# A change to a kernel

A Trainium2 kernel in raw Bass. Each change is traced through the code before it is run; then its result is given, and at the end why.

## The inputs

From the reference program:

~~~python
D_MODEL = 1024
BATCH = 1
SEQ = 2048
DEPTH = 1
DEC_BATCH = 1
DEC_SEQ = 32
PAST_LEN = 2048
CHUNK = 64
CONV_DIM = D_MODEL // 2
CONV_W = 3
N_HEADS = 8
HEAD_DIM = 64
ATT_DIM = N_HEADS * HEAD_DIM
QBLOCK = 128
FORGET_BIAS = 2.0
LN_EPS = 1e-5
ALPHA = (2.0 * DEPTH) ** 0.25
BETA = (8.0 * DEPTH) ** -0.25
IN_COLS = 4 * CONV_DIM + 3 * ATT_DIM + N_HEADS + ATT_DIM + 2 * D_MODEL
kernel_name = "hybrid_shortconv_fox_stream_step"
_drawn_inputs = setup_inputs
def setup_inputs(seed: int = 0) -> dict:
    key = jax.random.key(seed)
    ks = jax.random.split(key, 18)
    n = jax.random.normal
    f32 = jnp.float32
    return {
        "x_prompt": n(ks[0], (BATCH, SEQ, D_MODEL), f32),
        "x_sample": n(ks[1], (DEC_BATCH, DEC_SEQ, D_MODEL), f32),
        "cache_k": n(ks[2], (DEPTH, DEC_BATCH, PAST_LEN, N_HEADS, HEAD_DIM), f32),
        "cache_v": n(ks[3], (DEPTH, DEC_BATCH, PAST_LEN, N_HEADS, HEAD_DIM), f32),
        "cache_logf": jax.nn.log_sigmoid(FORGET_BIAS + n(ks[4], (DEPTH, DEC_BATCH, PAST_LEN, N_HEADS), f32)),
        "state_conv": n(ks[5], (DEPTH, DEC_BATCH, CONV_W - 1, CONV_DIM), f32),
        "ln_in_g": 1.0 + 0.02 * n(ks[6], (D_MODEL,), f32),
        "ln_in_b": 0.02 * n(ks[7], (D_MODEL,), f32),
        "w_in": n(ks[8], (DEPTH, D_MODEL, IN_COLS), f32) * D_MODEL ** -0.5,
        "b_f": FORGET_BIAS + 0.1 * n(ks[9], (DEPTH, N_HEADS), f32),
        "conv_w": n(ks[10], (DEPTH, CONV_W, CONV_DIM), f32) * CONV_W ** -0.5,
        "w_proj_a": n(ks[11], (DEPTH, CONV_DIM, D_MODEL), f32) * (CONV_DIM ** -0.5 * BETA),
        "w_proj_b": n(ks[12], (DEPTH, ATT_DIM, D_MODEL), f32) * (ATT_DIM ** -0.5 * BETA),
        "w_out": n(ks[13], (DEPTH, D_MODEL, D_MODEL), f32) * (D_MODEL ** -0.5 * BETA),
        "ln_g": 1.0 + 0.02 * n(ks[14], (DEPTH, D_MODEL), f32),
        "ln_b": 0.02 * n(ks[15], (DEPTH, D_MODEL), f32),
    }
def setup_inputs(seed=0):
    import zlib
    import numpy as np
    out = dict(_drawn_inputs(seed))
    spreads = {}
    factors = {'cache_k': 6.839,
     'cache_v': 5.028,
     'cache_logf': 8.0,
     'state_conv': 4.178,
     'ln_g': 2.875,
     'ln_b': 2.865}
    for name, (base, spread) in spreads.items():
        noise = np.random.default_rng([zlib.crc32(name.encode()), seed]).standard_normal(out[name].shape)
        drawn = base * np.exp(spread * noise) if base else spread * noise
        out[name] = __import__('jax').numpy.asarray(drawn.astype(out[name].dtype))
    for name, factor in factors.items():
        out[name] = (out[name] * factor).astype(out[name].dtype)
    return out
~~~

## The kernel

This version passes the check below. Parts that the changes do not touch are left out, as marked.

~~~python
from contextlib import ExitStack
import concourse.bass as bass
from concourse import mybir
F32 = mybir.dt.float32
F32R = mybir.dt.float32r
BF16 = mybir.dt.bfloat16
ALU = mybir.AluOpType
ACT = mybir.ActivationFunctionType
AX_X = mybir.AxisListType.X
P = 128
D = 1024
KT = D // P
SEQ = 2048
DEC = 32
PAST = 2048
T = SEQ + DEC
# ... lines 17 to 20 left out
H = 8
HD = 64
ATT = H * HD
CONV = 512
CW = 3
NB = SEQ // P
QW = 512
NQ = SEQ // QW
# ... lines 29 to 36 left out
HK = KT // 2
# ... lines 38 to 52 left out
def build(nc, x_prompt, x_sample, cache_k, cache_v, cache_logf, state_conv, ln_in, w_tiles, w_f, b_f,
# ... lines 54 to 63 left out
    s = dict(
# ... lines 65 to 69 left out
        ybh=dram("yb_hi", (ATT, T)), ybl=dram("yb_lo", (ATT, T)),
# ... lines 71 to 73 left out
    g_out = [nc.alloc_semaphore(name=f"g_out{i}") for i in range(2)]
# ... lines 75 to 81 left out
def tools(nc, ctx, held, tag):
    def sb(name, shape, dt=F32):
        return ctx.enter_context(nc.sbuf_tensor(f"{tag}_{name}", shape, dt))
    def pb(name, shape=(P, 512), dt=F32):
        return ctx.enter_context(nc.psum_tensor(f"{tag}_{name}", list(shape), dt))
    def sem(name):
        held.append(nc.alloc_semaphore(name=f"{tag}_{name}"))
# ... lines 89 to 99 left out
    sb, me = Place(nc, "at"), Stage()
# ... lines 101 to 141 left out
        for what, before in (("k", 2), ("v", 1)):
# ... lines 143 to 159 left out
def front(nc, held, s, g_out, lead, x_prompt, x_sample, ln_in, w_tiles, w_f, b_f, conv_w, cache_logf, state_conv, ident, causal,
          k_prompt, v_prompt, logf_prompt, conv_prompt, k_sample, v_sample, logf_sample, conv_sample):
    with ExitStack() as ctx:
        _, pb, sem = tools(nc, ctx, held, "fr")
        sb = Place(nc, "fr")
# ... lines 165 to 184 left out
        small = sb("small", [P, 64], 53008)
# ... lines 186 to 198 left out
        power, bias, last_c = small[:, 34:35], small[0:H, 35:36], small[0:H, 36:37]
# ... lines 200 to 233 left out
        f_done, zl_done, z_done, soft, logf_done, summed, fhi_done, flo_done, lr_out, ck_out = (
            sem(x) for x in ("f_done", "zl", "z_done", "soft", "logf", "summed", "fhi", "flo", "lr_out",
# ... lines 236 to 298 left out
        def _(sp):
# ... lines 300 to 344 left out
            def split_out(i, n, hi, lo):
                tok, w = tokens(i)
                sp.wait_ge(ol_done, n + 1)
                for to, of in ((hi, oh), (lo, ol)):
                    sp.dma_start(s[to][channels(i), tok], of[:, n % 2, 0:w].bitcast(F32)).then_inc(oh_out[n % 2], 16)
# ... lines 350 to 370 left out
            def load_lead():
                sp.wait_ge(x_lo, x_before(NG))
                sp.wait_ge(ol_done, 4 * 9 + 2)
                for to, of in ((km0, s["kh"]), (qm0, s["qh"])):
                    sp.dma_start(to[0:HD, :].bitcast(F32), of[0:HD, 0:SEQ]).then_inc(lead_in, 16)
# ... lines 376 to 381 left out
            def load_lead_main(n):
                sp.wait_ge(*ck_all)
                to, of = ((ks0[0:HD], s["kh"]), (qs0[0:HD], s["ql"]), (ks0[HD:P], s["kl"]), (qs0[HD:P], s["qh"]))[n]
                sp.dma_start(to.bitcast(F32), of[0:HD, 0:SEQ]).then_inc(lead.main_in, 16)
# ... lines 386 to 397 left out
            def load_lead_next():
                sp.wait_ge(lead_ones, 7)
                rows = slice(HD, 2 * HD)
                for to, of in ((km1[0:HD, :], s["kh"][rows, 0:SEQ]), (qm1[0:HD, :], s["qh"][rows, 0:SEQ]),
                               (km1[HD:HD + 2, :], s["ck"][:, 1:2, 0:SEQ].rearrange("a h t -> a (h t)"))):
                    sp.dma_start(to.bitcast(F32), of).then_inc(lead.max_in1, 16)
# ... lines 404 to 411 left out
            sp.dma_start(bias[:, :], b_f).then_inc(wf_in, 16)
# ... lines 413 to 421 left out
            for i in range(NSETS + 2):
# ... lines 423 to 478 left out
                if i % PER == 4 and i < NSETS:
                    sp.wait_ge(flo_done, g + 1)
                    n = GT if g < NG - 1 else LAST_PROMPT
                    for x, of in enumerate((fz, fe)):
                        sp.dma_start(s["ck"][x, :, g * GT:g * GT + n], of[:, 0:n]).then_inc(ck_out, 16)
# ... lines 484 to 500 left out
                if i == 2 * PER + 14:
                    sp.wait_ge(past_lo, 2)
                    for x, of in enumerate(past_h):
                        at = SEQ + x * PAST // 2
                        sp.dma_start(s["ck"][0, :, at:at + PAST // 2], of[:, :]).then_inc(ck_out, 16)
                    sp.dma_start(s["ck"][1, :, SEQ:SEQ + PAST], past_c[:, :]).then_inc(ck_out, 16)
                    for x, of in enumerate((fz, fe)):
                        sp.dma_start(s["ck"][x, :, SEQ + PAST:CKW], of[:, LAST_PROMPT:LAST_VALID]).then_inc(ck_out, 16)
# ... lines 509 to 709 left out
        def _(act):
# ... lines 711 to 740 left out
            def evict_norm(n):
# ... lines 742 to 744 left out
                for half in range(2):
                    u = uses["norm", n, half]
                    act.wait_ge(turned, u + 1)
                    for k in range(HK):
                        c = half * HK + k
                        last = act.activation(ht[:, c, at:at + rows], tb[u % 2][:, k * P:k * P + rows], ACT.Identity,
                                              bias=factors[:, 1, c:c + 1], scale=factors[:, 0, c:c + 1])
                    last.then_inc(t_read, 1)
            def evict_first(batch, c):
                at, w = batch * 3 * P, (3 * P, GT - 3 * P)[batch]
                act.wait_ge(turned, uses["first", batch, c] + 1)
                act.activation(ht[:, c, at:at + w], first_banks[batch][c][:, 0:w], ACT.Identity,
                               bias=factors[:, 1, c:c + 1], scale=factors[:, 0, c:c + 1]).then_inc(t_read, 1)
# ... lines 758 to 835 left out
            for i in range(1, NSETS + 2):
# ... lines 837 to 916 left out
                if live and i % PER == 4:
                    n = GT if g < NG - 1 else LAST_PROMPT
                    act.wait_ge(summed, g + 1)
# ... lines 920 to 944 left out
                if i == 2 * PER + 12:
                    act.wait_ge(summed, NG + 1)
# ... lines 947 to 958 left out
                if live and i % PER == 2:
# ... lines 960 to 964 left out
                    act.activation(fe, fe, ACT.Ln, bias=1.0).then_inc(soft, 1)
        @block.vector
        def _(dve):
            def stat(n):
# ... lines 969 to 976 left out
                dve.tensor_scalar(var[r, b:b + 1], mv[r, b, 1:2], EPS, None, ALU.add).then_inc(var_done, 1)
# ... lines 978 to 982 left out
            def sums_w(i):
# ... lines 984 to 986 left out
                dve.tensor_tensor(operand(i, 4), operand(i, 4), operand(i, 5), ALU.add).then_inc(w_sum, 1)
# ... lines 988 to 1030 left out
            def whole_max():
                dve.wait_ge(unit_read, NU)
                dve.tensor_reduce(row_max[:, :], piece_max[:, :, :], AX_X, ALU.max).then_inc(maxed, 1)
# ... lines 1034 to 1062 left out
            def taps(i):
                j, r, g = KINDS[i % PER][1], i // 6, i // PER
                L = GT if g < NG - 1 else GT + CW - 1
                for x in range(1, CW):
                    dve.wait_ge(conv_done, 3 * r + x)
                    dve.scalar_tensor_tensor(out=conv[:, 0:L], in0=U[:, x:x + L], scalar=cw[:, j, x:x + 1],
                                             in1=conv[:, 0:L], op0=ALU.mult, op1=ALU.add).then_inc(conv_done, 1)
# ... lines 1070 to 1091 left out
            def last_sum(g):
                dve.wait_ge(*x_ready(g, 2))
                dve.wait_ge(x_sum, 4 * g + 3)
                dve.tensor_tensor(upper[:, :, AH], upper[:, :, AH], tmp[1], ALU.subtract).then_inc(x_sum, 1)
            def second_sum(i):
# ... lines 1097 to 1099 left out
                dve.tensor_tensor(u2[:, :], bank_b[:, 0:CK], p1[:, :], ALU.add).then_inc(u2_done, 1)
            lower, upper = ht[:, 0:HK], ht[:, HK:KT]
# ... lines 1102 to 1113 left out
            dve.tensor_tensor(tmp[0], upper[:, :, BH], lower[:, :, BH], ALU.subtract).then_inc(x_sum, 1)
# ... lines 1115 to 1125 left out
            dve.tensor_tensor(tmp[1], upper[:, :, BH], lower[:, :, BH], ALU.subtract).then_inc(x_sum, 1)
# ... lines 1127 to 1145 left out
            for i in range(1, NSETS + 2):
# ... lines 1147 to 1151 left out
                if i == 2:
# ... lines 1153 to 1156 left out
                    dve.tensor_tensor(wf32[:, 0:HK, :], wf32[:, 0:HK, :], wf32[:, HK:KT, :], ALU.add).then_inc(wf_sum, 1)
# ... lines 1158 to 1171 left out
                if 1 < i <= NSETS:
                    dve.wait_ge(prod, done(i - 1, 6))
                    dve.wait_ge(c11_done, i)
                    dve.tensor_tensor(res[:, (i - 1) % 2, 0, BH], bank_c[:, 0:CK], u2[:, :], ALU.add).then_inc(c12_done, 1)
# ... lines 1176 to 1191 left out
                if live:
                    dve.wait_ge(prod, done(i, 3))
                    dve.wait_ge(c22_done, i)
                    dve.tensor_tensor(u3[:, :], bank_b[:, 0:CK], p1[:, :], ALU.add).then_inc(u3_done, 1)
# ... lines 1196 to 1205 left out
                if live:
# ... lines 1207 to 1209 left out
                    dve.tensor_tensor(res[:, b, 1, BH], bank_c[:, 0:CK], u3[:, :], ALU.add).then_inc(c22_done, 1)
# ... lines 1211 to 1223 left out
                if live:
                    dve.wait_ge(prod, done(i, 5))
                    dve.tensor_tensor(res[:, b, 1, AH], bank_d[:, 0:CK], u3[:, :], ALU.add).then_inc(c21_done, 1)
# ... lines 1227 to 1235 left out
                if g < NG - 1 and i % PER == 20:
# ... lines 1237 to 1239 left out
                    dve.tensor_tensor(tmp[0], upper[:, :, BH], lower[:, :, BH], ALU.subtract).then_inc(x_sum, 1)
                if g < NG - 1 and i % PER == 21:
                    dve.tensor_tensor(lower[:, :, BH], lower[:, :, BH], lower[:, :, AH], ALU.subtract).then_inc(x_sum, 1)
                if g < NG - 1 and i % PER == 22:
                    dve.wait_ge(x_sum, 4 * (g + 1) + 2)
                    dve.tensor_tensor(tmp[1], upper[:, :, BH], lower[:, :, BH], ALU.subtract).then_inc(x_sum, 1)
                if live and i % PER == 1:
                    for c in range(2):
                        at = slice(c * CK, (c + 1) * CK)
                        dve.wait_ge(zl_done, 2 * g + c + 1)
                        dve.scalar_tensor_tensor(out=fz[:, at], in0=fb[c][gate_row(g, c):gate_row(g, c) + H, 0:CK], scalar=bias[:, :], in1=fcum[:, at],
                                                 op0=ALU.add, op1=ALU.add).then_inc(z_done, 1)
                if live and i % PER == 3:
# ... lines 1253 to 1259 left out
                    dve.tensor_tensor_scan(fcum[:, 0:n], ones[:, 0:1].broadcast_to([H, n]), flf[:, 0:n], last_c[:, :] if g else 0.0,
                                           ALU.mult, ALU.add).then_inc(summed, 1)
                    dve.wait_ge(summed, g + 1)
# ... lines 1263 to 1278 left out
                if i == 2 * PER + 11:
                    dve.wait_ge(past_sum, 4)
                    tail = slice(LAST_PROMPT, LAST_VALID)
                    dve.tensor_tensor_scan(fcum[:, tail], ones[:, 0:1].broadcast_to([H, DEC]), flf[:, tail], past_c[:, PAST - 1:PAST],
                                           ALU.mult, ALU.add).then_inc(summed, 1)
                if i == 2 * PER + 13:
                    dve.wait_ge(summed, NG + 1)
# ... lines 1286 to 1322 left out
def project(pe, out, parts):
    for i, (w_hi, w_lo, x_hi, x_lo) in enumerate(parts):
        pe.matmul(out, w_hi, x_hi, start=(i == 0), stop=False)
        pe.matmul(out, w_hi, x_lo, start=False, stop=False)
        last = pe.matmul(out, w_lo, x_hi, start=False, stop=(i == len(parts) - 1))
    return last
def rest(nc, held, s, g_out, lead, cache_k, cache_v, causal, blocks, wpa_tiles, wpb_tiles, w_out, ln_in, ln_out, y_prompt, y_sample):
    with ExitStack() as ctx:
        att = prompt_attention(nc, held, s, g_out, lead, causal)
        sam = sample_attention(nc, held, s, att, cache_k, cache_v, blocks)
        mrg = merge(nc, held, s, g_out, att, sam, wpa_tiles, wpb_tiles)
# ... lines 1334 to 1336 left out
        def _(sp):
            att.sync(sp, sam)
            tail_loads(sp, s, att, sam, mrg, out)
        @block.tensor
        def _(pe):
            att.tensor(pe)
# ... lines 1343 to 1346 left out
        def _(act):
            att.scalar(act)
# ... lines 1349 to 1352 left out
        def _(dve):
            att.vector(dve, sam)
# ... lines 1355 to 1358 left out
        def _(pool):
            att.gpsimd(pool, sam)
            sam.gpsimd(pool)
            out.gpsimd(pool)
def prompt_attention(nc, held, s, g_out, lead, causal):
    st_ = Stage()
    with ExitStack() as ctx:
        _, pb, sem = tools(nc, ctx, held, "at")
        sb = Place(nc, "at")
# ... lines 1368 to 1371 left out
        RING = 4
        wide_mask = sb("wide_mask", [P, QW], 28672)
        p_hi = sb("p_hi", [P, RING, QW], 30720, F32R)
        p_lo = sb("p_lo", [P, RING, QW], 32768, F32R)
        zb = sb("zb", [HD, 2, SEQ], 34880)
        y = sb("y", [HD + 1, 2, SEQ], 38976)
# ... lines 1378 to 1383 stand in the diff
        sums = sb("sums", [P, NB], 49840)
        rcp = sb("rcp", [P, NB], 49856)
        ks, qs = main[:, :, 0], main[:, :, 1]
        v_hi, v_lo = (main[:, :, 2 + x].rearrange("p a (b c) -> p a b c", c=P) for x in range(2))
        s_bank = [pb(f"s{i}") for i in range(RING)]
        o_bank = [pb(f"o{i}") for i in range(2)]
# ... lines 1390 to 1408 left out
        y_out = [sem(f"y_out{i}") for i in range(NQ)]
        steps = [(q, kb) for q in range(NQ) for kb in range(4 * q + 4)]
        NS = len(steps)
        ends = [steps.index((q, 4 * q + 3)) for q in range(NQ)]
# ... lines 1413 to 1418 left out
        FINISH = {20 + 4 * q + x + x // 2: (q, x) for x in range(3) for q in range(NQ)}
# ... lines 1420 to 1422 left out
            return per * (h // slots + (1 if h % slots else 0))
        st_.eye, st_.mask, st_.eye_b = eye, mask, eye_b
        st_.rows_done = rows_done
        st_.all_p, st_.all_pv, st_.all_read = (lo_done, NS * H + RING), (pv_done, NS * H + RING), (o_read, NQ * H + 2)
        st_.head6_done = pv_done, NS * (H - 1) + RING
        st_.scaled, st_.gated = (y_scaled, NQ * H), (y_gated, NQ * H)
# ... lines 1429 to 1434 stand in the diff
                sp.dma_start(qm[h % 3][HD + 2 + i:HD + 3 + i, :].bitcast(F32).rearrange("a (t q) -> a t q", q=P),
# ... lines 1436 to 1442 stand in the diff
            sp.wait_ge(o_read, NQ * h + q + 3)
            sp.dma_start(s["sums"][h:h + 1, q * QW:(q + 1) * QW], y[HD:HD + 1, h % 2, q * QW:(q + 1) * QW])\
              .then_inc(sum_out, 16)
        def sums_load(sp, h):
            sp.wait_ge(sum_out, 64 * h + 64)
            sp.dma_start(sums[:, :], s["sums"][h:h + 1, :].rearrange("a (p b) -> (a p) b", p=P)).then_inc(sums_in, 16)
# ... lines 1449 to 1454 left out
        st_.y_store, st_.sum_store, st_.sums_load, st_.rcp_store, st_.rcp_load = (
            y_store, sum_store, sums_load, rcp_store, rcp_load)
        def sync(sp, sam):
            def load_max(h):
                rows, m = slice(h * HD, (h + 1) * HD), h % 3
                for to, of in ((km[m][0:HD], s["kh"][rows, 0:SEQ]), (qm[m][0:HD], s["qh"][rows, 0:SEQ]),
                               (km[m][HD:HD + 2], s["ck"][:, h:h + 1, 0:SEQ].rearrange("a h t -> a (h t)"))):
                    sp.dma_start(to.bitcast(F32), of).then_inc(max_in[m], 16)
            def load_main(h):
                rows, b = slice(h * HD, (h + 1) * HD), h % 2
                for to, of in ((ks[0:HD, b], s["kh"][rows, 0:SEQ]), (qs[0:HD, b], s["ql"][rows, 0:SEQ]),
                               (ks[HD:P, b], s["kl"][rows, 0:SEQ]), (qs[HD:P, b], s["qh"][rows, 0:SEQ])):
                    sp.dma_start(to.bitcast(F32), of).then_inc(main_in[b], 16)
                for to, of in ((v_hi, s["vh"]), (v_lo, s["vl"])):
                    sp.dma_start(to[:, b, :, 0:HD].bitcast(F32), of[0:SEQ, rows].rearrange("(b p) c -> p b c", p=P))\
                      .then_inc(main_in[b], 16)
            for h in range(H):
# ... lines 1472 to 1493 left out
                if h:
                    y_store(sp, h - 1, 0)
                sum_store(sp, h, 2)
                if h:
                    y_store(sp, h - 1, 1)
                if h + 1 < H:
                    max_rows(sp, h + 1)
                if h:
                    y_store(sp, h - 1, 2)
                    y_store(sp, h - 1, 3)
        def tensor(pe):
            def scores(h, b, st):
                q, kb = steps[st]
                d = max(0, kb - 4 * q)
                keys, cols = slice(kb * P, (kb + 1) * P), slice(d * P, QW)
                asked = slice(q * QW + d * P, (q + 1) * QW)
# ... lines 1510 to 1526 left out
            def values(h, b, st):
# ... lines 1528 to 1532 left out
                if kb == 0:
                    pe.wait_ge(o_read, NQ * h + q + 1)
# ... lines 1535 to 1574 left out
        def upper(act, h, b, q):
            act.wait_ge(y_gated, NQ * h + q + 1)
            if h:
                act.wait_ge(y_out[q], 32 * h)
            act.activation(y_hi[:, q, :], y[0:HD, b, q * QW:(q + 1) * QW], ACT.Copy).then_inc(yh_done, 1)
        st_.upper = upper
        def scalar(act):
# ... lines 1582 to 1585 left out
            def probs(h, st):
# ... lines 1587 to 1605 left out
        def invert(dve, h):
# ... lines 1607 to 1609 left out
            dve.reciprocal(rcp[:, :], sums[:, :]).then_inc(rcp_done, 1)
        st_.invert = invert
        def vector(dve, sam):
            def low(h, st):
                q, kb = steps[st]
                cols = slice(max(0, kb - 4 * q) * P, QW)
# ... lines 1616 to 1619 left out
            def unit(h, u, bank):
                i, c = units[u]
                width = min((c + 1) * QW, (i + 1) * P) - c * QW
                dve.wait_ge(unit_done, NU * (h - 1) + u + 1)
                if c < i // 4:
                    dve.tensor_reduce(piece_max[:, i, c:c + 1], bank[:, 0:width], AX_X, ALU.max)\
                       .then_inc(unit_read, 1)
                else:
                    dve.tensor_tensor_reduce(out=bank[:, 0:width], in0=bank[:, 0:width], in1=wide_mask[:, QW - width:QW],
                                             scale=1.0, scalar=-3e38, op0=ALU.add, op1=ALU.max,
                                             accum_out=piece_max[:, i, c:c + 1]).then_inc(unit_read, 1)
            def whole_max(h):
# ... lines 1632 to 1634 left out
                dve.tensor_reduce(row_max[:, :], piece_max[:, :, :], AX_X, ALU.max).then_inc(maxed, 1)
# ... lines 1636 to 1641 left out
            def take(h, b, q):
                dve.wait_ge(pv_done, NS * h + ends[q] + 1 + RING)
                if h > 1:
                    dve.wait_ge(yl_done, NQ * (h - 1))
                dve.tensor_copy(y[:, b, q * QW:(q + 1) * QW], o_bank[q % 2][0:HD + 1, :]).then_inc(o_read, 1)
            def head(h, b, more=True):
                for st in range(NS):
# ... lines 1649 to 1659 left out
                    if b and st == 1:
                        take(h - 1, 1 - b, NQ - 1)
                    if st == INVERT and h:
                        invert(dve, h - 1)
                if b:
                    take(h, b, NQ - 1)
            dve.memset(wide_mask[:, 0:QW - P], 0.0).then_inc(mask_made, 1)
            dve.wait_ge(mask_turned, 1)
            dve.tensor_copy(wide_mask[:, QW - P:QW], m_bank[1][:, 0:P]).then_inc(mask_made, 1)
# ... lines 1669 to 1675 left out
        def scale(pool, h, b, q):
# ... lines 1677 to 1679 left out
            at = y[0:HD, b, q * QW:(q + 1) * QW]
            pool.tensor_tensor(at, at, rcp_all[:, q * QW:(q + 1) * QW], ALU.mult).then_inc(y_scaled, 1)
        def gate(pool, h, b, q):
            pool.wait_ge(y_scaled, NQ * h + q + 1)
            at = y[0:HD, b, q * QW:(q + 1) * QW]
# ... lines 1685 to 1691 stand in the diff
            for t in (km[2], qm[2]):
                pool.memset(t[HD:HR, :].bitcast(F32), 1.0).then_inc(ones_set, 1)
            pool.wait_ge(ones_set, 2)
            pool.memset(v_hi[:, 1, :, HD:P].bitcast(F32), 1.0).then_inc(ones_set, 1)
            pool.memset(v_lo[:, 1, :, HD:P].bitcast(F32), 0.0).then_inc(ones_set, 1)
# ... lines 1697 to 1705 left out
        st_.sync, st_.tensor, st_.scalar, st_.vector, st_.gpsimd = sync, tensor, scalar, vector, gpsimd
    return st_
def sample_attention(nc, held, s, att, cache_k, cache_v, blocks):
    me = Stage()
    with ExitStack() as ctx:
        _, pb, sem = tools(nc, ctx, held, "sa")
        sb = Place(nc, "sa")
        NK = NB + 1
        KEYS = PAST + DEC
        PAIRS = H // 2
        HQ = H * DEC
        PIECE = 4 * P
        NP = PAST // PIECE
        GF = ATT // 2
        WIDE = HQ + 2 * DEC
        NT = NB // 2 + 1
        ND = NB // 2
        k_rows = sb("k_rows", [P, NP, 4, ATT], 0)
# ... lines 1724 to 1733 left out
        y_hi = sb("y_hi", [P, PAIRS, DEC], 25216, F32R)
        y_lo = sb("y_lo", [P, PAIRS, DEC], 25344, F32R)
        probs = sb("probs", [P, 2, KEYS], 30720)
# ... lines 1737 to 1740 left out
        zb = sb("zb", [P, PAIRS, DEC], 52432)
        pick32 = sb("pick32", [2 * H, HQ], 16384)
        pick = sb("pick", [2 * H, HQ], 52816, F32R)
        mask_b = sb("mask_b", [P, 4, DEC], 53072, BF16)
        ckn = sb("ckn", [2 * H, DEC], 53136, F32R)
# ... lines 1746 to 1751 stand in the diff
        t_bank = [pb(f"t{i}") for i in range(2)] + last_t
        eye, eye_b = att.eye, att.eye_b
        cleared, masked, picked, pick_in, early_in, past_in, vn_in = (
            sem("cleared"), sem("masked"), sem("picked"), sem("pick_in"), sem("early_in"), sem("past_in"), sem("vn_in"))
        k_in = [sem(f"k_in{i}") for i in range(NP)]
# ... lines 1757 to 1760 left out
        scored, copied, piece_maxed, maxed, shifted, exped = (
            sem("scored"), sem("copied"), sem("piece_maxed"), sem("maxed"), sem("shifted"), sem("exped"))
        p_turned, ph_done, pl_done, pv_done, summed, rcp_done = (
            sem("p_turned"), sem("ph"), sem("pl"), sem("pv"), sem("summed"), sem("rcp"))
        rows_done, y_turned, y_done, yh_done, yl_done = (
            sem("rows"), sem("y_turned"), sem("y"), sem("yh"), sem("yl"))
        me.NP, me.ND = NP, ND
        me.scored, me.out = scored, out
        me.all_low_v = (v_lo_done, 2), (v_lo_own, ND - 2)
        me.turned, me.all_values = turned, (pv_done, NT)
        me.turns_read, me.rows_read, me.gates_done = (pl_done, NT), (rows_done, 2), (y_done, 4)
# ... lines 1772 to 1775 left out
        def turned_part(n):
            return (P, 2 * HQ) if n < NT - 1 else (DEC, HQ)
# ... lines 1778 to 1780 left out
        def masks(dve):
            for h in range(4):
                dve.tensor_copy(mask_b[:, h, :], att.mask[:, 0:DEC]).then_inc(masked, 1)
        def early_loads(sp):
            sp.wait_ge(cleared, 2)
            for to, of in ((q_hi, s["qh"]), (q_lo, s["ql"])):
                for i in range(2):
                    sp.dma_start(to[i * HD:(i + 1) * HD, :].rearrange("p (a x) -> p a x", a=PAIRS)
                                 [:, :, i * DEC:(i + 1) * DEC].bitcast(F32),
                                 of[:, SEQ:T].rearrange("(a i p) q -> i p a q", i=2, p=HD)[i]).then_inc(early_in, 16)
            for to, of in zip(kT[2], (s["kh"], s["kl"])):
                sp.dma_start(to[:, :, :].bitcast(F32), of[:, SEQ:T].rearrange("(a p) q -> p a q", p=P)).then_inc(early_in, 16)
# ... lines 1793 to 1795 left out
        def key_loads(sp):
            sp.wait_ge(*att.head6_done)
            for c in range(NP):
# ... lines 1799 to 1808 left out
        def load_new_v(sp):
            sp.wait_ge(*att.scaled)
            for to, of in zip(vn, (s["vh"], s["vl"])):
                sp.dma_start(to[:, :].bitcast(F32), of[SEQ:T, :]).then_inc(vn_in, 16)
        def store_y(sp):
            sp.wait_ge(yl_done, 1)
            for to, of in ((s["ybh"], y_hi), (s["ybl"], y_lo)):
                sp.dma_start(to[:, SEQ:T].rearrange("(a p) q -> p a q", p=P), of[:, :, :].bitcast(F32)).then_inc(out, 16)
# ... lines 1817 to 1822 left out
            eng.tensor_tensor(v_lo[:, two, :], v_rows[:, d], v_hi[:, two, :].bitcast(F32), ALU.subtract).then_inc(done, 1)
        def gpsimd(pool):
            h, b = H - 1, (H - 1) % 2
            for d in range(2):
                low_v(pool, d, v_lo_done)
            for q in range(NQ):
# ... lines 1829 to 1834 stand in the diff
            def copy_scores(c):
                for g in range(2):
                    keys = piece(c)
                    act.wait_ge(scored, 2 * c + g + 1)
                    act.activation(probs[:, g, keys], s_bank[g][:, 0:keys.stop - keys.start], ACT.Copy)\
                       .then_inc(copied, 1)
# ... lines 1841 to 1847 stand in the diff
                if n >= 2:
                    act.wait_ge(pv_done, n - 1)
                act.activation(p_hi[0:rows, n % 2, 0:cols], t_bank[n % 4][0:rows, 0:cols], ACT.Copy)\
                   .then_inc(ph_done, 1)
            def high_v(d):
                act.wait_ge(v_in[d], 16)
                act.activation(v_hi[:, 2 * d:2 * d + 2, :], v_rows[:, d], ACT.Copy).then_inc(v_hi_done, 1)
            act.wait_ge(picked, 1)
            for c in range(NP):
                if c >= 2:
                    act.wait_ge(scored, 2 * (c - 2) + 2)
# ... lines 1859 to 1865 left out
            copy_scores(NP - 1)
            copy_scores(NP)
            act.wait_ge(copied, 2 * NP + 2)
            att.upper(act, H - 1, (H - 1) % 2, 0)
            act.wait_ge(shifted, 1)
            exps(0)
            exps(1)
            upper(0)
            upper(1)
# ... lines 1875 to 1882 stand in the diff
            upper(4)
            upper(5)
            exps(4)
            mrg.high_w(act, 0, 0)
            upper(6)
            upper(7)
            mrg.high_w(act, 0, 1)
            upper(NT - 1)
# ... lines 1891 to 1893 left out
            act.activation(y_hi[:, :, :], y[:, :, :], ACT.Copy).then_inc(yh_done, 1)
        def vector(dve, mrg):
            def max_scores(c):
                for g in range(2):
                    keys = piece(c)
                    dve.wait_ge(copied, 2 * c + g + 1)
                    dve.tensor_reduce(piece_max[:, g, c:c + 1], probs[:, g, keys], AX_X, ALU.max)\
# ... lines 1901 to 1908 left out
            for c in range(NP):
# ... lines 1910 to 1914 left out
                if c == 0:
                    att.invert(dve, H - 1)
                if c:
                    max_scores(c - 1)
            dve.wait_ge(*att.head6_lows)
            low_v(dve, 4, v_lo_own)
            max_scores(NP - 1)
            max_scores(NP)
            dve.wait_ge(piece_maxed, 2 * NP + 2)
            dve.tensor_reduce(row_max, piece_max, AX_X, ALU.max).then_inc(maxed, 1)
            dve.wait_ge(maxed, 1)
            dve.tensor_scalar(shift, row_max, -SCALE, None, ALU.mult).then_inc(shifted, 1)
            low_v(dve, 5, v_lo_own)
            for n in range(NT):
                lower(n)
# ... lines 1930 to 1947 stand in the diff
            for q in att.y_out:
                dve.wait_ge(*q)
            for g in range(2):
                dve.tensor_scalar(y_rows[:, g, :], o_bank[g][:, 0:GF], rcp[:, g:g + 1], None, ALU.mult)\
                   .then_inc(rows_done, 1)
            mrg.low_w(dve, 0, 2)
# ... lines 1954 to 1963 left out
            dve.tensor_tensor(y_lo[:, :, :], y[:, :, :], y_hi[:, :, :].bitcast(F32), ALU.subtract).then_inc(yl_done, 1)
            mrg.low_w(dve, 0, 3)
        def tensor(pe, mrg):
            def scores(c):
# ... lines 1968 to 1970 left out
                slot = kT[2 if c == NP else c % 2]
                forget = ckn[:, :] if c == NP else ck[:, keys]
                for g in range(2):
# ... lines 1974 to 1978 left out
                    for a in (2 * g, 2 * g + 1):
                        own = slice(a * HQ + g * P, a * HQ + (g + 1) * P)
                        for x, k in ((q_hi, 0), (q_lo, 0), (q_hi, 1)):
                            last = pe.matmul(to, x[:, own], slot[k][:, a, :], start=False,
                                             stop=(c < NP and a == 2 * g + 1 and k == 1))
                    if c == NP:
                        last = pe.matmul(to, mask_b[:, :, :].rearrange("p h q -> p (h q)"), eye_b[:, 0:DEC],
                                         start=False, stop=True)
                    last.then_inc(scored, 1)
            def turn(n):
                pe.wait_ge(exped, 2 * (n // 2) + 2)
# ... lines 1990 to 1992 left out
                for kb in range(2 * n, min(2 * n + 2, NK)):
                    for g in range(2):
                        at = (kb % 2) * HQ + g * P
                        last = pe.transpose(t_bank[n % 4][0:rows, at:at + P], probs[:, g, kb * P:kb * P + rows],
                                            eye[:, :])
                last.then_inc(p_turned, 1)
            def values(n):
# ... lines 2000 to 2002 left out
                elif n < NT - 1:
# ... lines 2004 to 2007 left out
                for kb in range(2 * n, min(2 * n + 2, NK)):
                    for g in range(2):
                        own = slice((kb % 2) * HQ + g * P, (kb % 2) * HQ + (g + 1) * P)
                        feat = slice(g * GF, (g + 1) * GF)
                        hi, lo = (v_hi[:, kb, feat], v_lo[:, kb, feat]) if n < NT - 1 else (vn[0][:, feat], vn[1][:, feat])
                        for i, (x, v) in enumerate(((p_hi, hi), (p_lo, hi), (p_hi, lo))):
# ... lines 2014 to 2016 left out
            pe.wait_ge(att.rows_done, H - 1)
            for c in range(NP):
                pe.wait_ge(k_in[c], 16)
                for t in range(4 * c, 4 * c + 4):
                    if t == 2:
                        pe.wait_ge(*att.all_p)
# ... lines 2023 to 2039 left out
            pe.wait_ge(*att.all_read)
# ... lines 2041 to 2053 left out
def merge(nc, held, s, g_out, att, sam, wpa_tiles, wpb_tiles):
    me = Stage()
    with ExitStack() as ctx:
        _, pb, sem = tools(nc, ctx, held, "mg")
        sb = Place(nc, "mg")
        YT = CONV // P
        UNIT = YT * CH
        names = ("yah", "yal", "ybh", "ybl")
        at = {(0, "yah"): 22528, (0, "yal"): 44096, (0, "ybh"): 45760, (0, "ybl"): 47424}
# ... lines 2063 to 2079 left out
        NT = D // P // 4
# ... lines 2081 to 2084 left out
        me.IT, me.NT, me.chunk_done = IT, NT, chunk_done
        me.all_gated, me.all_added, me.all_split = (gated, NT * IT), (added, NT * IT), (w_lo_done, 4 * NT)
        me.gated, me.added = gated, added
        me.m_out = m_out
        def load_w(sp, t, b):
# ... lines 2090 to 2092 left out
            for x, tiles in enumerate((wpa_tiles, wpb_tiles)):
                sp.dma_start(raw[b % 2][:, x * YT:(x + 1) * YT], tiles[n]).then_inc(w_in[b % 2], 16)
        def load_y(sp, n, *which):
            tok = slice(n * CH, (n + 1) * CH)
            for name in which:
                sp.dma_start(ys[n, name][:, :, :].bitcast(F32), s[name][:, tok].rearrange("(k p) t -> p k t", p=P))\
                  .then_inc(y_in[n], 16)
# ... lines 2100 to 2106 left out
        def step(sp, t, n, b):
            c = IT * t + 4 * n + b
            if n < NCH - 1 or t + 1 < NT:
# ... lines 2110 to 2114 left out
              .then_inc(m_out[b % 2], 16)
        me.load_w, me.load_y, me.load_gates, me.step, me.items, me.names = load_w, load_y, load_gates, step, items, names
        def high_w(act, t, b):
            n = 4 * t + b
            act.wait_ge(w_in[b % 2], 32 * (n // 2) + 32)
            if n in (2, 3):
# ... lines 2121 to 2126 stand in the diff
        def low_w(dve, t, b):
            dve.wait_ge(w_hi_done, 4 * t + b + 1)
            dve.tensor_tensor(w_lo[b][:, :, :], raw[b % 2][:, :, :], w_hi[b][:, :, :].bitcast(F32), ALU.subtract)\
                .then_inc(w_lo_done, 1)
        me.high_w, me.low_w = high_w, low_w
        def scalar(act, out):
            for t in range(NT):
                for n, b in items:
                    if n == NCH - 1 and t + 1 < NT:
                        high_w(act, t + 1, b)
                    if t == NT - 1 and (n, b) in out.LOW_AT:
                        out.high_w(act, out.LOW_AT.index((n, b)))
                    store(act, t, n, b)
                    if t == NT - 1 and n == NCH - 1 and b >= 2:
                        out.high(act, b - 2)
        def vector(dve, out):
            for t in range(NT):
                for n, b in items:
# ... lines 2145 to 2155 left out
                    dve.tensor_tensor(mixed[:, b % 2], part[:, b % 2, 0], part[:, b % 2, 1], ALU.add).then_inc(added, 1)
                    if n == NCH - 1 and t + 1 < NT:
                        low_w(dve, t + 1, b)
                    if t == NT - 1 and (n, b) in out.LOW_AT:
                        out.low_w(dve, out.LOW_AT.index((n, b)))
                    if t == NT - 1 and n == NCH - 1 and b >= 2:
                        out.low(dve, b - 2)
        def item(pe, t, n, b):
# ... lines 2164 to 2175 left out
            for x, (hi, lo) in enumerate((("yah", "yal"), ("ybh", "ybl"))):
# ... lines 2177 to 2181 left out
        def tensor(pe):
            for t in range(NT):
# ... lines 2184 to 2188 left out
def output_norm(nc, held, s, mrg, w_out, ln_in, ln_out, y_prompt, y_sample):
    me = Stage()
    with ExitStack() as ctx:
        _, pb, sem = tools(nc, ctx, held, "ln")
        sb = Place(nc, "ln")
# ... lines 2194 to 2201 left out
        shift = sb("shift", [P, D], 48192)
# ... lines 2203 to 2210 left out
        small = sb("small", [P, 64], 49216)
# ... lines 2212 to 2222 left out
        y_out = [sem(f"y_out{i}") for i in range(2)]
        w_hi_done, w_lo_done, m_hi_done, m_lo_done, proj_done = (
            sem("w_hi"), sem("w_lo"), sem("m_hi"), sem("m_lo"), sem("proj"))
        summed, stats_done, aggr_done, mv_done, rstd_done, gained, y_done = (
            sem(x) for x in ("summed", "stats", "aggr", "mv", "rstd", "gained", "y"))
# ... lines 2228 to 2237 left out
        def load_consts(sp):
            sp.wait_ge(*mrg.chunk_done(0))
            sp.dma_start(gain[:, :], ln_out[0:1, :].broadcast_to([P, D])).then_inc(const_in, 16)
            sp.dma_start(shift[:, :], ln_out[1:2, :].broadcast_to([P, D])).then_inc(const_in, 16)
# ... lines 2242 to 2260 left out
        def load_h(sp, t):
            if t >= 2:
                sp.wait_ge(summed, t - 1)
# ... lines 2264 to 2267 left out
        def store(sp, t):
            sp.wait_ge(y_done, t + 1)
            rows = rows_of(t)
            if t == N - 1:
                for half in range(2):
                    cols = slice(half * 512, (half + 1) * 512)
                    sp.wait_ge(y_done, t + half + 1)
                    sp.dma_start(y_prompt[place[t] * P:(place[t] + 1) * P, cols], y[t % 2][:, cols]).then_inc(y_out[t % 2], 16)
                return
            sp.dma_start(y_sample if t == FEW else y_prompt[place[t] * P:(place[t] + 1) * P, :], y[t % 2][0:rows]).then_inc(y_out[t % 2], 16)
        me.load_w, me.load_consts, me.load_in_factors, me.load_m, me.load_h = load_w, load_consts, load_in_factors, load_m, load_h
        def sync(sp):
# ... lines 2280 to 2285 left out
            sp.wait_ge(y_out[0], 16 * 10)
            sp.wait_ge(y_out[1], 16 * 8)
# ... lines 2288 to 2301 left out
        def tensor(pe):
# ... lines 2303 to 2317 left out
            for t in range(N):
# ... lines 2319 to 2322 left out
                else:
                    pe.wait_ge(summed, t - 3)
# ... lines 2325 to 2349 left out
        def vector(dve):
            def residual(t):
# ... lines 2352 to 2355 left out
                dve.tensor_tensor(h[b][r], h[b][r], in_shift[r, :], ALU.add).then_inc(h_done, 1)
            def low_rows(t):
# ... lines 2358 to 2360 left out
                dve.tensor_tensor(h[t % 2][0:DEC], h[t % 2][0:DEC], banks[t % 4][DEC:2 * DEC], ALU.add).then_inc(low_rows_added, 1)
                dve.wait_ge(low_rows_added, 1)
            def total(t, part, cols, parts):
# ... lines 2364 to 2366 left out
                dve.tensor_tensor(y[b][r, cols], h[b][r, cols], banks[t % 4][r, cols], ALU.add).then_inc(summed, 1)
                dve.wait_ge(summed, t + part + 1)
# ... lines 2369 to 2371 left out
            def norm(t, pieces):
# ... lines 2373 to 2376 left out
                dve.tensor_scalar(var[r, b:b + 1], mv[r, b, 1:2], EPS, None, ALU.add).then_inc(mv_done, 1)
# ... lines 2378 to 2381 left out
                for first, end in ((0, D),) if t < N - 1 else HALVES:
                    cols = slice(first, end)
                    dve.scalar_tensor_tensor(out=y[b][r, cols], in0=y[b][r, cols], scalar=rstd[r, b:b + 1], in1=shift[r, cols],
                                             op0=ALU.mult, op1=ALU.add).then_inc(y_done, 1)
# ... lines 2386 to 2390 left out
            for of in (in_gain, in_shift):
                dve.tensor_scalar(of[:, :], of[:, :], ALPHA, None, ALU.mult).then_inc(in_scaled, 1)
            dve.wait_ge(in_scaled, 2)
            for t in range(N):
                residual(t)
                if t >= 2:
                    dve.wait_ge(y_out[t % 2], 16 * (t // 2))
# ... lines 2398 to 2417 left out
def tail_loads(sp, s, att, sam, mrg, out):
    h = H - 1
    att.sum_store(sp, h, 3)
    sam.load_v(sp, 0)
    att.sums_load(sp, h)
    sam.load_v(sp, 1)
    att.rcp_store(sp, h)
    sam.load_v(sp, 2)
    att.rcp_load(sp, h)
    sam.load_v(sp, 3)
    sp.wait_ge(sam.scored, 6)
    mrg.load_gates(sp, 0, 0, 0)
    mrg.load_gates(sp, 0, 0, 1)
    mrg.load_y(sp, 0, "yah")
    sam.load_new_v(sp)
# ... lines 2433 to 2446 stand in the diff
    mrg.load_gates(sp, 0, 0, 2)
    sam.store_y(sp)
    mrg.load_gates(sp, 0, 0, 3)
    mrg.load_y(sp, 2, *mrg.names)
    mrg.load_y(sp, 3, *mrg.names)
    sp.wait_ge(sam.out, 32)
    for n, b in mrg.items:
        mrg.step(sp, 0, n, b)
        if (n, b) == (0, 3):
            mrg.load_y(sp, 4, *mrg.names)
# ... lines 2457 to 2516 left out
~~~

## The check

Each version is built for the chip and then run in the instruction-level simulator with its race detector on. The run must end, and the outputs must be finite and agree with the reference within bounds. A version can fail by a data race, a semaphore race, a deadlock, NaN or inf, wrong values, a read of memory that it has not written, or a refusal by the build. The simulator fills memory that was never written with NaN and refuses most reads of bytes that still belong to an earlier tile.

## Change 1, to the kernel above

~~~diff
--- before.py
+++ after.py
@@ -1378,6 +1378,7 @@
         rcp_all = sb("rcp_all", [HD, SEQ], 18432)
         y_hi = sb("y_hi", [HD, NQ, QW], 24576, F32R)
         y_lo = sb("y_lo", [HD, NQ, QW], 47168, F32R)
+        y_lo7 = sb("y_lo7", [HD, NQ, QW], 49872, F32R)
         mask = sb("mask", [P, P], 49344)
         eye, eye_b, mask_b = lead.eye, lead.eye_b, lead.mask_b
         piece_max, row_max, neg_max, neg_rows = lead.piece_max, lead.row_max, lead.neg_max, lead.neg_rows
@@ -1429,6 +1430,7 @@
         st_.highs, st_.lows = (yh_done, NQ * H), (yl_done, NQ * H)
         st_.head6_lows = yl_done, NQ * (H - 1)
         st_.y_out = [(q, 32 * H) for q in y_out]
+        st_.y_out_first = [(q, 32 * (H - 1) + (32 if i == 0 else 0)) for i, q in enumerate(y_out)]
         def max_rows(sp, h):
             sp.wait_ge(rows_done, h)
             for i in range(2):
@@ -1436,7 +1438,7 @@
                              neg_rows[i * NB:(i + 1) * NB, :]).then_inc(m_in[h % 3], 16)
         def y_store(sp, h, q):
             sp.wait_ge(yl_done, NQ * h + q + 1)
-            for to, of in ((s["ybh"], y_hi), (s["ybl"], y_lo)):
+            for to, of in ((s["ybh"], y_hi), (s["ybl"], y_lo7 if h == H - 1 else y_lo)):
                 sp.dma_start(to[h * HD:(h + 1) * HD, q * QW:(q + 1) * QW], of[:, q, :].bitcast(F32))\
                   .then_inc(y_out[q], 16)
         def sum_store(sp, h, q):
@@ -1685,7 +1687,8 @@
             pool.tensor_tensor(at, at, zb[:, b, q * QW:(q + 1) * QW], ALU.mult).then_inc(y_gated, 1)
         def lower(pool, h, b, q):
             pool.wait_ge(yh_done, NQ * h + q + 1)
-            pool.tensor_tensor(y_lo[:, q, :], y[0:HD, b, q * QW:(q + 1) * QW], y_hi[:, q, :].bitcast(F32),
+            to = y_lo7 if h == H - 1 else y_lo
+            pool.tensor_tensor(to[:, q, :], y[0:HD, b, q * QW:(q + 1) * QW], y_hi[:, q, :].bitcast(F32),
                                ALU.subtract).then_inc(yl_done, 1)
         st_.scale, st_.gate, st_.lower = scale, gate, lower
         def gpsimd(pool, sam):
@@ -1746,6 +1749,7 @@
         small = sb("small", [P, 32], 53168)
         piece_max = small[:, 0:2 * (NP + 1)].rearrange("p (g c) -> p g c", g=2)
         row_max, shift, sums, rcp = (small[:, 10 + 2 * i:12 + 2 * i] for i in range(4))
+        piece_sums = small[:, 18:18 + 2 * (NP + 1)].rearrange("p (g c) -> p g c", g=2)
         last_t = [pb(f"t{i}") for i in (2, 3)]
         s_bank = [pb(f"s{i}") for i in range(2)]
         o_bank = [pb(f"o{i}") for i in range(2)]
@@ -1829,6 +1833,7 @@
                 att.scale(pool, h, b, q)
             for q in range(NQ):
                 att.gate(pool, h, b, q)
+            pool.wait_ge(scored, 2 * NP + 2)
             for q in range(NQ):
                 att.lower(pool, h, b, q)
         def scalar(act, mrg):
@@ -1841,7 +1846,7 @@
             def exps(c):
                 for g in range(2):
                     act.activation(probs[:, g, piece(c)], probs[:, g, piece(c)], ACT.Exp, scale=SCALE,
-                                   bias=shift[:, g:g + 1]).then_inc(exped, 1)
+                                   bias=shift[:, g:g + 1], accum_out=piece_sums[:, g, c:c + 1]).then_inc(exped, 1)
             def upper(n):
                 rows, cols = turned_part(n)
                 act.wait_ge(p_turned, n + 1)
@@ -1875,8 +1880,8 @@
             for q in range(1, NQ):
                 att.upper(act, H - 1, (H - 1) % 2, q)
             exps(2)
+            upper(2)
             high_v(2 * NP - 2)
-            upper(2)
             upper(3)
             high_v(2 * NP - 1)
             exps(3)
@@ -1930,18 +1935,18 @@
                 if n == 1:
                     dve.wait_ge(*att.gated)
                     low_v(dve, 2, v_lo_own)
+                if n == 2:
                     low_v(dve, 3, v_lo_own)
                 if n in (4, 5):
                     dve.wait_ge(*att.lows)
                     low_v(dve, n + 2, v_lo_own)
                 if n == 6:
                     mrg.low_w(dve, 0, 0)
-                if n >= NT - 3 and n < NT - 1:
-                    g = n - (NT - 3)
+                if n == NT - 2:
                     dve.wait_ge(exped, 2 * NP + 2)
-                    dve.tensor_reduce(sums[:, g:g + 1], probs[:, g, :], AX_X, ALU.add).then_inc(summed, 1)
+                    dve.tensor_reduce(sums, piece_sums, AX_X, ALU.add).then_inc(summed, 1)
             mrg.low_w(dve, 0, 1)
-            dve.wait_ge(summed, 2)
+            dve.wait_ge(summed, 1)
             dve.reciprocal(rcp, sums).then_inc(rcp_done, 1)
             dve.wait_ge(rcp_done, 1)
             dve.wait_ge(pv_done, NT)
@@ -2121,6 +2126,8 @@
                 act.wait_ge(*sam.all_values)
             if n == 3:
                 act.wait_ge(sam.scored, 2 * sam.NP + 2)
+                for q in att.y_out:
+                    act.wait_ge(*q)
             if t:
                 act.wait_ge(proj_done, IT * t - 3 + b)
             act.activation(w_hi[b][:, :, :], raw[b % 2][:, :, :], ACT.Copy).then_inc(w_hi_done, 1)
@@ -2433,14 +2440,19 @@
     sp.wait_ge(sam.scored, 8)
     mrg.load_w(sp, 0, 0)
     mrg.load_w(sp, 0, 1)
-    for q in range(NQ):
-        att.y_store(sp, h, q)
-    for q in att.y_out:
+    mrg.load_y(sp, 0, "yal")
+    att.y_store(sp, h, 0)
+    att.y_store(sp, h, 1)
+    for q in att.y_out_first:
         sp.wait_ge(*q)
-    mrg.load_y(sp, 0, "yal", "ybh", "ybl")
+    mrg.load_y(sp, 0, "ybh", "ybl")
+    att.y_store(sp, h, 2)
+    att.y_store(sp, h, 3)
     mrg.load_w(sp, 0, 2)
     mrg.load_w(sp, 0, 3)
     for q in sam.all_low_v:
+        sp.wait_ge(*q)
+    for q in att.y_out:
         sp.wait_ge(*q)
     mrg.load_y(sp, 1, *mrg.names)
     sp.wait_ge(*sam.all_values)
~~~

### Trace

**Step 1. The diff, hunk by hunk.**
- 1378: new `y_lo7`, [64, 4, 512] F32R at 49872.
- 1429: new wait list `y_out_first`: 256 for q=0, 224 for q=1..3.
- 1436 and 1685: head 7 stores from and writes to `y_lo7`; heads 0..6 keep `y_lo`.
- 1746: `piece_sums`, columns 18..27 of the sample `small`.
- 1829: Pool waits `scored` >= 10 before head 7's `lower`.
- 1841: `exps` adds `accum_out`.
- 1875: `upper(2)` moves ahead of `high_v(6)`.
- 1930: `low_v(3)` moves from n=1 to n=2; two reductions over `probs` become one over `piece_sums`; `summed` now ends at 1.
- 2121: `high_w` n=3 also waits for all of `y_out`.
- 2433: `yal` loads earlier; `ybh`/`ybl` load after `y_out_first`; stores 2 and 3 come later; the full `y_out` wait moves down, before chunk 1's loads.

**Step 2. Address units and the extent of `y_lo7`.** `zb` at 34880 holds 2*2048 = 4096 elements and `y` starts at 38976, so addresses count 4-byte words. `y_lo7` covers 49872..51920. `rcp`, [P,16] at 49856, ends at exactly 49872. The sample `zb` starts at 52432. The end, 51920 words or 207680 bytes, lies below the sample `small`'s end at 53200 words. There is no space problem.

**Step 3. What shares 49872..51920?** The placements of lines 1724-1733 and 1737-1740 are left out. `q_hi` and `q_lo` are sliced up to PAIRS*HQ = 1024 columns, so together they take at least 2048 words, the size of the new buffer; that they sit there is only plausible. If the occupant is a score operand, is it free? The last score matmul makes `scored` 10, and Pool waits `scored, 2 * NP + 2` = 10. The increment sits on the matmul itself, a completion signal by the Trainium skill's PSUM page. The score operands are then finished with.

**Step 4. Can the new Pool wait deadlock?** `lower` already waits `yh_done` >= 29. Head 7's `upper` on ACT follows `copy_scores(NP)`, which waits `scored` up to 10. The new wait adds no dependency that was not already implied. The printed DVE wait ahead of the final maxima is `head6_lows`, which is 28, and head 7's lows are not needed for it. No cycle appears.

**Step 5. Who overwrites `y_lo7` afterwards?** In `high_w`, n=3 carries the `scored` wait in the passing code, which suggests `w_hi[3]` uses score-operand space. It now waits `y_out[q]` >= 256 for every q, meaning that both DMAs of all eight heads have landed and their source reads are over. DVE's `low_w(0, 2)` and `low_w(0, 3)` follow its own `y_out` waits. `w_hi[0..2]`, `w_lo[0]` and `w_lo[1]` have unprinted addresses; this cannot be settled from the printed lines.

**Step 6. Chunk 0 loads against the old `y_lo`.** Offsets 44096, 45760 and 47424 differ by 1664 = 4*416, so CH = 416. `ybh` covers 45760..47424 and `ybl` 47424..49088; both overlap `y_lo` at 47168..49216. Does head 7 still touch it? No: its writer uses `to = y_lo7`, and its store picks `y_lo7 if h == H - 1`. Heads 0..6 store 32 per q, so 7*32 = 224 on each semaphore ends every read of `y_lo`. That is what `y_out_first` demands.

**Step 7. DRAM side.** Chunk 0 reads tokens 0..415, inside q=0 (0..511). `y_out[0]` must reach 256, so all eight heads' rows of that block are in DRAM. Chunk 1 reads 416..831, crossing q=0 and q=1. It follows `for q in att.y_out: sp.wait_ge(*q)`. Both are covered.

**Step 8. Is the wait of 224 on `y_out[1]` a semaphore race?** The store of head 7, q=1 is already issued when SP waits for 224. The DMA page warns that increments of two DMAs in flight can mix. Before that store, SP waited `yl_done` >= 30; that needs Pool's lower, which needs `yh_done` >= 30, which needs ACT's `act.wait_ge(y_out[q], 32 * h)` = 224. Head 6's increments were therefore complete before head 7's could start. For q=2 and q=3 the head 7 stores are issued after the waits. For q=0 the value is the full total.

**Step 9. Early `yal`.** It fills 44096..45760 after `scored` >= 8. Scores 0..3 are complete then, and c=4 reads `kT[2]`, so slots 0 and 1 are free. Their addresses are unprinted. `y` ends at 43072 and `y_lo` starts at 47168, so neither is touched. `yah` is loaded in the same way after `scored` >= 6, which fits the slot 0 and slot 1 release points. `load_y` adds 16 per name, and the chunk total stays 64.

**Step 10. SP progress.** `y_store(h,0)` and `y_store(h,1)` wait on Pool lows that depend on scores and ACT only. Stores 2 and 3 precede `load_w(0,2)`, so the DVE's `y_out` waits can be met. ACT's `high_w` n=3 waits only on stores SP issues before `load_w(0,3)`, whose data that call needs anyway.

**Step 11. ACT reorder.** `upper(2)` waits `p_turned` 3 and `pv_done` 1. `turn(2)` needs `exped` 4, reached by `exps(0)` and `exps(1)`. `values(0)` uses value tiles 0 and 1, that is d=0, not d=6. Its exact count wait is left out, as is PE's order. Only a wait for d=6's high half would form a cycle, and no printed line asks for one.

**Step 12. `low_v(3)`.** DVE's order remains 4, 5, 2, 3, 6, 7, so `v_lo_own` counts keep their meaning. `lower(2)` now precedes `low_v(3)`; its buffer reuse needs `values(0)`, whose low half Pool makes. d=3 is needed by `values(3)`. For n=2 the `gated` wait has already run at n=1.

**Step 13. Sums.** The four pairs `row_max`, `shift`, `sums` and `rcp` take columns 10..17; `piece_sums` takes 18..27 of 32. For c=0..4 each `exps` writes one [P,1] fp32 column per g, ten in all. ACTIVATE has an accumulator output that sums fp32 results along the free dimension. The pieces are 4*512 + 32 = 2080 = KEYS, so each element is counted once. At n=7 DVE waits `exped` 10, and reduces [P,2,5] over X into [P,2], the same form as `row_max, piece_max`. `summed` reaches 1, the reciprocal waits for 1. The removed reductions carried only the `exped` wait, which stays. Rounding changes slightly.

**Step 14. Forecast.** No printed line yields a fault. The riskiest new access is Pool's write of `y_lo7` over sample operands, closed by `pool.wait_ge(scored, 2 * NP + 2)` before it and by the `y_out` waits in `high_w` after it. What remains is the unprinted placement of other buffers there, which would show as a data race. A pass is expected.

Verdict before the run: it passes the check (chance of passing: 82 in 100).

### Result

The version passed the check.

## Why change 1 passed

A near version failed with a data race:

~~~text
RaceCondition: Single-core race (core 0)
READ(yb_hi) without proper synchronization with prior op WRITE(yb_hi) that updates at_y_out1 to 240, but this READ only waited on at_y_out1 >= 224 since its last clear or decrement (96 increments before that are not counted). Both are SDMA packets (numbered per (queue, engine) ring, over the whole run, in the order their producers registered them): prior is packets on HWDGE queue of SP (qSPDynamicHW) engines 0,1,2,3,4,5,6,7,8,9,10,11,12,13,14,15 (#988 on engine 0); current is packets on HWDGE queue of SP (qSPDynamicHW) engines 0,1,2,3,4,5,6,7,8,9,10,11,12,13,14,15 (#1002 on engine 0): the two  [cut]
[cut]
~~~

From that version to this one:

~~~diff
--- before.py
+++ after.py
@@ -2453,4 +2453,6 @@
     for q in sam.all_low_v:
         sp.wait_ge(*q)
+    for q in att.y_out:
+        sp.wait_ge(*q)
     mrg.load_y(sp, 1, *mrg.names)
     sp.wait_ge(*sam.all_values)
~~~

The most fragile place is the DRAM hand-off of head 7's rows. `y_out_first` asks 256 of `y_out[0]` but only 32*7 = 224 of the other three. That is enough for chunk 0, which reads tokens 0..415, all inside q=0.

Chunk 1 reads tokens 416..831 and so needs q=1 (512..1023). Head 7's stores there take `y_out[1]` from 224 to 240 for `yb_hi`, then to 256 for `yb_lo`. Here `for q in att.y_out:` with `sp.wait_ge(*q)` stands before `mrg.load_y(sp, 1, *mrg.names)` and demands 256 of every q.

The near version lacks exactly those two lines. Its message names a READ of `yb_hi` that waited only for `at_y_out1 >= 224`, against a WRITE that updates it to 240. The write is head 7's q=1 high store. The read is likely chunk 1's `ybh` load, the first that needs those tokens.

Both transfers are on SP's queue. The rule, from the Trainium skill's DMA page, is that a queue does not order a DMA that reads after one that writes; the completion semaphore at its full count does. The message applies the same rule.

The on-chip reuse holds too: chunk 0's `ybh` and `ybl` overlay the old `y_lo`, whose reads end at 224, while head 7 uses `y_lo7`.

The trace in hindsight. The forecast was right. Step 7 decided it: chunk 1 crosses from q=0 into q=1 and follows the full `y_out` wait, which is the wait the near version lacked. Steps 6, 7 and 8 supply the counts 224, 256 and 30, and they recount correctly.

One clause of step 10 is too narrow: head 7's lows do not depend on scores and ACT only. `upper` waits `y_gated`, `gate` waits `y_scaled`, and `scale` multiplies by `rcp_all`, which comes from DVE's `invert` and from loads that SP issues earlier in `tail_loads`. The step's conclusion is unchanged. 

Step 3 guessed that `q_hi` and `q_lo` lie under `y_lo7`. Steps 5 and 9 left the weight-buffer and `kT` addresses open, and step 11 left open PE's order and the exact wait in `values(0)`. The pass settles these only for the simulated run: no race, refusal or deadlock was reported. It does not reveal the addresses.

To carry over. When one wait for all stores is split so that early loads can start sooner, compute each load's token range against the blocks that every semaphore covers, and check that the full count is still awaited before the first load that crosses into a later block, even on the same DMA queue.
